# A change to a kernel

A Trainium2 kernel in Tile. Each change is traced through the code before it is run; then its result is given, and at the end why.

## The inputs

From the reference program:

~~~python
D_MODEL = 1024
BATCH = 1
SEQ = 512
DEPTH = 2
GRID_W = 64
CTX_LEN = 256
Q_BLOCK = 128
ROPE_THETA = 10000.0
NORM_EPS = 1e-6
NEG_INF = -1e30
MLA_HEADS = 4
MLA_NOPE = 64
MLA_ROPE = 32
MLA_V = 64
MLA_Q_RANK = 256
MLA_KV_RANK = 128
DIFF_HEADS = 4
DIFF_D = 32
NA_HEADS = 4
NA_D = 64
NA_ROWS = 8
NA_COLS = 16
NA_QCOLS = 16
NA_BAND = 2 * NA_COLS
GQA_HEADS = 4
GQA_KV_HEADS = 2
GQA_D = 64
D_FF = 2816
CONV_W = 3
MIX_SPLITS = (
    MLA_Q_RANK, MLA_KV_RANK, MLA_ROPE,
    DIFF_HEADS * 2 * DIFF_D, DIFF_HEADS * 2 * DIFF_D, DIFF_HEADS * 2 * DIFF_D,
    NA_HEADS * NA_D, NA_HEADS * NA_D, NA_HEADS * NA_D,
    GQA_HEADS * GQA_D, GQA_KV_HEADS * GQA_D, GQA_KV_HEADS * GQA_D,
)
IN_COLS = sum(MIX_SPLITS)
MIX_WIDTH = MLA_HEADS * MLA_V + DIFF_HEADS * 2 * DIFF_D + NA_HEADS * NA_D + GQA_HEADS * GQA_D
kernel_name = 'hybrid_parallel_head_dit_block'
~~~

The reference program's inputs, by name, type and shape:

~~~text
x: float32 [1, 512, 1024]
c: float32 [1, 1024]
ctx: float32 [1, 256, 1024]
c_ctx: float32 [1024]
w_mod: float32 [2, 1024, 6144]
b_mod: float32 [2, 6144]
g_mix: float32 [2, 1024]
w_in: float32 [2, 1024, 2464]
w_out: float32 [2, 1024, 1024]
mla_q_a_g: float32 [2, 256]
mla_w_uq: float32 [2, 256, 384]
mla_kv_a_g: float32 [2, 128]
mla_w_ukv: float32 [2, 128, 512]
mla_q_g: float32 [2, 96]
mla_k_g: float32 [2, 96]
diff_q_g: float32 [2, 32]
diff_k_g: float32 [2, 32]
diff_lq1: float32 [2, 32]
diff_lk1: float32 [2, 32]
diff_lq2: float32 [2, 32]
diff_lk2: float32 [2, 32]
diff_subln_g: float32 [2, 64]
na_q_g: float32 [2, 64]
na_k_g: float32 [2, 64]
na_rpb: float32 [2, 4, 15, 31]
gqa_q_g: float32 [2, 64]
gqa_k_g: float32 [2, 64]
g_ffn: float32 [2, 1024]
w_up: float32 [2, 1024, 5632]
conv_w: float32 [2, 3, 5632]
conv_b: float32 [2, 5632]
w_down: float32 [2, 2816, 1024]
~~~

## The kernel

This version passes the check below.

~~~python
import math
from contextlib import ExitStack
import numpy as np
import concourse.bass as bass
import concourse.tile as tile
from concourse import mybir
from concourse.masks import make_identity
F32 = mybir.dt.float32
F32R = mybir.dt.float32r
AF = mybir.ActivationFunctionType
ALU = mybir.AluOpType
AX = mybir.AxisListType.X
PSUM = bass.MemoryType.PSUM
DRAM = bass.MemoryType.DRAM
P = 128
DM = 1024
NF = 8
TL = 512
TC = 256
T = 768
DEPTH = 2
DFF = 2816
NFF = 22
EPS = 1e-6
GRID = 64
O_CQ, O_CKV, O_KR = 0, 256, 384
O_DQ, O_DK, O_DV = 416, 672, 928
O_NQ, O_NK, O_NV = 1184, 1440, 1696
O_GQ, O_GK, O_GV = 1952, 2208, 2336
G_QA, G_KVA, G_MQ, G_MK = 0, 256, 384, 480
G_DQ, G_DK, G_NQ, G_NK, G_GQ, G_GK = 576, 608, 640, 704, 768, 832
G_LQ1, G_LK1, G_LQ2, G_LK2 = 896, 928, 960, 992
G_TOT = 1024
SC_MLA = 96 ** -0.5
SC_DIFF = 32 ** -0.5
SC_64 = 64 ** -0.5
BAND = (0, 8, 24, 32)
BCLS = (0, 1, 1, 2)
class Gen:
    def __init__(self, it, total):
        self.it, self.total, self.done, self.alive = it, float(total), 0.0, True
    def step(self):
        try:
            self.done += next(self.it) or 0.0
        except StopIteration:
            self.alive = False
    @property
    def frac(self):
        return self.done / self.total
def drain(it):
    for _ in it:
        pass
def weave(*streams):
    gs = [Gen(it, tot) for it, tot in streams]
    while True:
        live = [g for g in gs if g.alive]
        if not live:
            return
        min(live, key=lambda g: g.frac).step()
class Kern:
    def __init__(self, ctx, tc, ins, out):
        self.tc, self.nc, self.i, self.out = tc, tc.nc, ins, out
        self.n = 0
        pool = lambda **k: ctx.enter_context(tc.tile_pool(**k))
        self.cp = pool(name="cp", bufs=1)
        self.big = pool(name="big", bufs=1)
        self.ps = pool(name="ps", bufs=2, space=PSUM)
        self.dr = pool(name="dr", bufs=1, space=DRAM)
        self.dbg = {}
    BUFS = dict(a3=30, w4=13, p3=4, tm=8, tq=30, st=16, pw=3)
    def t(self, tag, shape, dt=F32):
        self.n += 1
        return self.big.tile(shape, dt, tag=tag, name=f"{tag}_{self.n}", bufs=self.BUFS[tag])
    def a3(self, dt=F32):
        return self.t("a3", [P, T], dt)
    def w4(self, dt=F32):
        return self.t("w4", [P, 1024], dt)
    def p3(self, dt=F32):
        return self.t("p3", [P, T], dt)
    def tm(self, dt=F32):
        return self.t("tm", [P, 256], dt)
    def tq(self):
        return self.t("tq", [P, P], F32)
    def st(self, n=16):
        return self.t("st", [P, 16], F32)[:, :n]
    def psum(self, tag, n=512):
        self.n += 1
        bufs = {"s": 2, "pt": 2, "o": 1, "acc": 1}[tag]
        return self.ps.tile([P, 1024 if tag == "s" else 512], F32, tag=tag, name=f"{tag}_{self.n}", bufs=bufs)
    def const(self, name, shape, dt=F32):
        return self.cp.tile(shape, dt, tag=name, name=name)
    def load(self, dst, src):
        self.nc.sync.dma_start(dst, src)
    def split(self, src, hi, lo, hi_eng="act", lo_eng="dve"):
        nc = self.nc
        if hi_eng == "act":
            nc.scalar.activation(hi, src, AF.Copy)
        elif hi_eng == "pool":
            nc.gpsimd.tensor_scalar(hi, src, 1.0, 0.0, op0=ALU.mult, op1=ALU.add)
        else:
            nc.vector.tensor_copy(hi, src)
        e = nc.vector if lo_eng == "dve" else nc.gpsimd
        e.tensor_tensor(lo, src, hi.bitcast(F32), op=ALU.subtract)
    def mm(self, out, lhsT, rhs, start, stop):
        self.nc.tensor.matmul(out, lhsT=lhsT, rhs=rhs, start=start, stop=stop)
    def mm3(self, out, lh, ll, rh, rl, start, stop):
        self.mm(out, lh, rh, start, False)
        self.mm(out, lh, rl, False, False)
        self.mm(out, ll, rh, False, stop)
    def tr(self, out, in_):
        k = in_.shape[0]
        self.nc.tensor.transpose(out, in_, self.ident[:k, :k])
    def rstd(self, ms_sum, inv_n, n):
        nc = self.nc
        m = self.st(n)
        nc.gpsimd.tensor_scalar(m, ms_sum, inv_n, EPS, op0=ALU.mult, op1=ALU.add)
        r = self.st(n)
        nc.gpsimd.tensor_tensor(r, m, self.mhalf[:, :n], op=ALU.pow)
        return r
    def setup(self):
        nc, i = self.nc, self.i
        self.ident = self.const("ident", [P, P])
        make_identity(nc, self.ident)
        self.ones = self.const("ones", [P, 1])
        nc.vector.memset(self.ones, 1.0)
        self.mhalf = self.const("mhalf", [P, 16])
        nc.vector.memset(self.mhalf, -0.5)
        self.pv = self.const("pv", [P, 256])
        self.cv = self.const("cv", [P, 4, 2, 44])
        rows = self.tm()
        self.load(rows, i["prow"])
        pt = self.psum("pt")
        for j in range(2):
            self.tr(pt[:, j * P:(j + 1) * P], rows[:, j * P:(j + 1) * P])
        nc.vector.tensor_copy(self.pv, pt[:, :256])
        cr = self.t("p3", [P, 3, P])
        self.load(cr, i["crow"])
        pt = self.psum("pt")
        for j in range(3):
            self.tr(pt[:, j * P:(j + 1) * P], cr[:, j, :])
        nc.vector.tensor_copy(self.cv.rearrange("p a b c -> p (a b c)"), pt[:, :352])
        self.sc = self.const("sc", [P, 8, 32])
        nc.vector.memset(self.sc, 0.0)
        nc.scalar.activation(self.sc[:, :, 0:2], self.pv[:, 130:146].rearrange("p (s k) -> p k s", s=2), AF.Silu)
        self.mT = [self.const(f"mT{l}", [P, 48, 2]) for l in range(DEPTH)]
        self.aA = [self.const(f"aA{l}", [P, 2, 8, 2]) for l in range(DEPTH)]
        self.xd = self.dr.tile([8, P, T], F32, name="xd")
        self.md = self.dr.tile([8, P, T], F32, name="md")
        self.tabs()
    def tabs(self):
        c = self.const
        self.gqa = c("g_kva", [P, 384])
        self.t_mqn = c("t_mqn", [P, 96])
        self.t_mkt = c("t_mkt", [P, 32])
        self.t_naq = c("t_naq", [P, 64])
        self.t_ctx = c("t_ctx", [P, 2, 96])
        self.t_rp = c("t_rp", [P, 2, 2, 4, 128])
        self.nlam = c("nlam", [P, 1])
    def load_x(self):
        nc = self.nc
        src = []
        for t in (4, 5, 0, 1, 2, 3):
            w = self.w4()
            self.load(w, self.i["x"][t * P:(t + 1) * P, :] if t < 4 else self.i["ctx"][(t - 4) * P:(t - 3) * P, :])
            src.append((t, w))
        src = dict(src)
        self.x = [self.a3() for _ in range(NF)]
        for c0, ts in ((TL, (4, 5)), (0, (0, 1)), (256, (2, 3))):
            for f in range(0, NF, 2):
                pt = self.psum("pt")
                for b in range(2):
                    for k, t in enumerate(ts):
                        self.tr(pt[:, b * 256 + k * P:b * 256 + (k + 1) * P], src[t][:, (f + b) * P:(f + b + 1) * P])
                nc.vector.tensor_copy(self.x[f][:, c0:c0 + 256], pt[:, 0:256])
                nc.scalar.activation(self.x[f + 1][:, c0:c0 + 256], pt[:, 256:512], AF.Copy)
    def mod(self, l, sc):
        nc = self.nc
        acc = self.psum("acc")
        w = self.i["w_mod"][l]
        for k in range(8):
            pcs = []
            for h in range(2):
                t = self.w4()
                self.load(t, w[k * P:(k + 1) * P, sc * 2048 + h * 1024:sc * 2048 + (h + 1) * 1024])
                pcs.append(t)
            for j in range(4):
                nc.tensor.matmul(acc[32 * j:32 * j + 32, :], lhsT=self.sc[:, k, :],
                                 rhs=pcs[j // 2][:, (j % 2) * 512:(j % 2 + 1) * 512],
                                 start=(k == 0), stop=(k == 7), tile_position=(0, 32 * j))
        sb = self.p3()
        nc.scalar.activation(sb[:, :512], acc, AF.Copy)
        pt = self.psum("pt")
        for m in range(4):
            self.tr(pt[:, m * P:(m + 1) * P], sb[:, m * P:(m + 1) * P])
        v = pt.rearrange("p (m j i) -> p j m i", m=4, j=4)[:, :, :, 0:2]
        for j in range(4):
            o = sc * 16 + j * 4
            nc.vector.tensor_tensor(self.mT[l][:, o:o + 4, :], v[:, j], self.pv[:, l * 48 + o:l * 48 + o + 4].unsqueeze(2).to_broadcast([P, 4, 2]), op=ALU.add)
        for which, (need, part, go) in enumerate(((0, 1, 96), (2, 4, 112))):
            if sc == need:
                s = self.mT[l][:, part * 8:part * 8 + 8, :]
                g = self.pv[:, go + l * 8:go + l * 8 + 8].unsqueeze(2).to_broadcast([P, 8, 2])
                nc.vector.scalar_tensor_tensor(self.aA[l][:, which], in0=s, scalar=1.0, in1=g, op0=ALU.add, op1=ALU.mult)
        yield 7000
    def norm(self, l, which, groups, hh, hl):
        nc = self.nc
        sh = self.mT[l][:, which * 24:which * 24 + 8, :]
        a = self.aA[l][:, which]
        for c0, s in groups:
            sl = slice(c0, c0 + 256)
            acc = self.tm()
            nc.scalar.activation(acc, self.x[0][:, sl], AF.Square)
            for f in range(1, NF):
                q = self.tm()
                nc.scalar.activation(q, self.x[f][:, sl], AF.Square)
                nc.vector.tensor_tensor(acc, acc, q, op=ALU.add)
            pt = self.psum("pt")
            for k in range(2):
                nc.tensor.matmul(pt[:, k:k + 1], lhsT=acc[:, k * P:(k + 1) * P], rhs=self.ones, start=True, stop=True)
            ss = self.st(2)
            nc.vector.tensor_copy(ss, pt[:, 0:2])
            r = self.rstd(ss, 1.0 / DM, 2)
            pr = self.psum("pt")
            for k in range(2):
                self.tr(pr[:, k * P:(k + 1) * P], r[:, k:k + 1].to_broadcast([P, P]))
            for f in range(NF):
                u = self.tm()
                nc.vector.tensor_tensor(u, self.x[f][:, sl], pr[:, :256], op=ALU.mult)
                h = self.tm()
                nc.scalar.activation(h, u, AF.Identity, scale=a[:, f, s:s + 1], bias=sh[:, f, s:s + 1])
                self.split(h, hh[f][:, sl], hl[f][:, sl], hi_eng="pool")
    def make_tabs(self, l):
        nc = self.nc
        rope = self.w4()
        self.load(rope[:, :768], self.i["rope"])
        rope = rope[:, :768].rearrange("p (a t d) -> p a t d", a=2, t=4)
        g = self.w4()
        self.load(g, self.i["gains"][l].unsqueeze(0).to_broadcast([P, G_TOT]))
        e = nc.gpsimd
        e.tensor_copy(self.gqa, g[:, 0:384])
        mq, mk = g[:, G_MQ:G_MQ + 96], g[:, G_MK:G_MK + 96]
        self.stt_pool(self.t_mqn[:, :64], mq[:, :64], mk[:, :64], SC_MLA)
        e.tensor_scalar(self.t_mqn[:, 64:96], mq[:, 64:96], SC_MLA, 0.0, op0=ALU.mult, op1=ALU.add)
        e.tensor_copy(self.t_mkt, mk[:, 64:96])
        self.stt_pool(self.t_naq, g[:, G_NQ:G_NQ + 64], g[:, G_NK:G_NK + 64], SC_64)
        e.tensor_scalar(self.t_ctx[:, 0, 0:32], g[:, G_DQ:G_DQ + 32], SC_DIFF, 0.0, op0=ALU.mult, op1=ALU.add)
        e.tensor_scalar(self.t_ctx[:, 0, 32:96], g[:, G_GQ:G_GQ + 64], SC_64, 0.0, op0=ALU.mult, op1=ALU.add)
        e.tensor_copy(self.t_ctx[:, 1, 0:32], g[:, G_DK:G_DK + 32])
        e.tensor_copy(self.t_ctx[:, 1, 32:96], g[:, G_GK:G_GK + 64])
        bc = lambda ap, n: ap.unsqueeze(1).to_broadcast([P, 4, n])
        for qk in range(2):
            for cs in range(2):
                o = self.t_rp[:, qk, cs]
                tail = self.t_mqn[:, 64:96] if qk == 0 else self.t_mkt
                e.tensor_tensor(o[:, :, 0:32], rope[:, cs, :, 0:32], bc(tail, 32), op=ALU.mult)
                e.tensor_tensor(o[:, :, 32:64], rope[:, cs, :, 0:32], bc(self.t_ctx[:, qk, 0:32], 32), op=ALU.mult)
                e.tensor_tensor(o[:, :, 64:128], rope[:, cs, :, 32:96], bc(self.t_ctx[:, qk, 32:96], 64), op=ALU.mult)
        pr = self.st(2)
        tmp = self.tm()
        lq = g[:, G_LQ1:G_LQ1 + 128].rearrange("p (a b c) -> p a b c", a=2, b=2)
        nc.vector.tensor_tensor(tmp[:, :64].rearrange("p (a c) -> p a c", a=2), lq[:, :, 0], lq[:, :, 1], op=ALU.mult)
        nc.vector.tensor_reduce(out=pr, in_=tmp[:, :64].rearrange("p (a c) -> p a c", a=2), axis=AX, op=ALU.add)
        ex = self.st(2)
        nc.scalar.activation(ex, pr, AF.Exp)
        lam_init = 0.8 - 0.6 * math.exp(-0.3 * l)
        nc.vector.tensor_tensor(self.nlam, ex[:, 1:2], ex[:, 0:1], op=ALU.subtract)
        nc.vector.tensor_scalar_add(self.nlam, self.nlam, -lam_init)
    def stt_pool(self, out, a, b, scale):
        e = self.nc.gpsimd
        e.tensor_tensor(out, a, b, op=ALU.mult)
        e.tensor_scalar(out, out, scale, 0.0, op0=ALU.mult, op1=ALU.add)
    def wload(self, src, cols, hi_eng="pool", lo_eng="dve"):
        res = []
        for h in range(2):
            raw, hi, lo = self.w4(), self.w4(F32R), self.w4(F32R)
            v = lambda t: t[:, :4 * cols].rearrange("p (k c) -> p k c", k=4)
            self.load(v(raw), src[h * 512:(h + 1) * 512, :].rearrange("(k p) c -> p k c", p=P))
            self.split(raw[:, :4 * cols], hi[:, :4 * cols], lo[:, :4 * cols], hi_eng, lo_eng)
            res.append((v(hi), v(lo)))
        return res
    def proj_tile(self, w, t, cols, ps):
        sl = slice(t * P, (t + 1) * P)
        for k in range(NF):
            wh, wl = w[k // 4]
            self.mm3(ps, self.hh[k][:, sl], self.hl[k][:, sl], wh[:, k % 4, :cols], wl[:, k % 4, :cols], k == 0, k == NF - 1)
    def rms_heads(self, raw, src, H, d, extra=None):
        nc = self.nc
        sq = self.tm()
        n = H * d
        nc.scalar.activation(sq[:, :n], src, AF.Square)
        ss = self.st(H)
        nc.vector.tensor_reduce(out=ss, in_=sq[:, :n].rearrange("p (h d) -> p h d", h=H), axis=AX, op=ALU.add)
        return ss
    def scale_heads(self, out, in_, r, H, d):
        self.nc.vector.tensor_tensor(out, in_, r.unsqueeze(2).to_broadcast([P, H, d]), op=ALU.mult)
    def rope_pool(self, outs, v, tC, tS, H, d, tmp):
        e = self.nc.gpsimd
        bc = lambda ap: ap.unsqueeze(1).to_broadcast([P, H, d])
        e.tensor_tensor(tmp, v, bc(tS), op=ALU.mult)
        e.tensor_tensor(v, v, bc(tC), op=ALU.mult)
        sw = lambda ap: ap.rearrange("p h (a s e) -> p (h a) s e", a=2, s=2)
        h = H // len(outs)
        for i, o in enumerate(outs):
            g = slice(i * h, (i + 1) * h)
            e.tensor_tensor(sw(o), sw(v[:, g]), sw(tmp[:, g])[:, :, ::-1, :], op=ALU.add)
    def gain_pool(self, v, g, H, d):
        self.nc.gpsimd.tensor_tensor(v, v, g.unsqueeze(1).to_broadcast([P, H, d]), op=ALU.mult)
    def qk_chunk(self, w, H, d, kind, qk, tiles, outs):
        nc = self.nc
        n = H * d
        for t in tiles:
            ps = self.psum("acc")
            self.proj_tile(w, t, n, ps[:, :n])
            outs[t] = self.qk_finish(ps[:, :n], H, d, kind, qk, t)
            yield 2650
    def qk_finish(self, src, H, d, kind, qk, t):
        nc = self.nc
        n = H * d
        nh = n // P
        hp = H // nh
        raw = self.tm()
        nc.scalar.activation(raw[:, :n], src, AF.Copy)
        ss = self.rms_heads(raw, src, H, d)
        r = self.rstd(ss, 1.0 / d, H)
        v = raw[:, :n].rearrange("p (h d) -> p h d", h=H)
        res = [self.tq() for _ in range(nh)]
        o = [x.rearrange("p (h d) -> p h d", h=hp) for x in res]
        if kind == "na" and qk == 1:
            for i in range(nh):
                self.scale_heads(o[i], v[:, i * hp:(i + 1) * hp], r[:, i * hp:(i + 1) * hp], hp, d)
            return res
        self.scale_heads(v, v, r, H, d)
        if kind == "na" or t >= 4:
            co = {"diff": 0, "gqa": 32}.get(kind)
            g = self.t_naq if kind == "na" else self.t_ctx[:, qk, co:co + d]
            for i in range(nh):
                nc.gpsimd.tensor_tensor(o[i], v[:, i * hp:(i + 1) * hp], g.unsqueeze(1).to_broadcast([P, hp, d]), op=ALU.mult)
            return res
        ro = {"diff": 32, "gqa": 64}[kind]
        tmp = self.tm()
        self.rope_pool(o, v, self.t_rp[:, qk, 0, t, ro:ro + d], self.t_rp[:, qk, 1, t, ro:ro + d], H, d,
                       tmp[:, :n].rearrange("p (h d) -> p h d", h=H))
        return res
    def v_split4(self, dst, src):
        nc = self.nc
        s = src.rearrange("p (a b d) -> p a b d", a=2, b=2)
        hi, lo = dst[:, :, 0::3, :], dst[:, :, 1:3, :]
        for a in range(2):
            nc.scalar.activation(hi[:, a], s[:, a], AF.Copy)
            nc.vector.tensor_tensor(lo[:, a], s[:, a], hi[:, a].bitcast(F32), op=ALU.subtract)
    def v_chunk(self, w, outs):
        for t in range(6):
            ps = self.psum("acc")
            self.proj_tile(w, t, 256, ps[:, :256])
            if t % 2 == 0:
                vt = self.w4(F32R)
            d = vt[:, (t % 2) * 512:(t % 2 + 1) * 512].rearrange("p (a s d) -> p a s d", a=2, s=4)
            self.v_split4(d, ps[:, :256])
            outs[t] = d
            yield 2650
    def transpose_split(self, src, b, rows, hi, lo, perm=False):
        nc = self.nc
        lat = [t for t in src if t < 4]
        cx = [t for t in src if t >= 4]
        for ts in (lat, cx):
            if not ts:
                continue
            pt = self.psum("pt")
            for j, t in enumerate(ts):
                self.tr(pt[:rows, j * P:(j + 1) * P], src[t][b][:, :rows])
            n, o = len(ts) * P, ts[0] * P
            if perm and ts is lat:
                for j in range(4):
                    i_ = pt[:rows, :n].rearrange("p (r c) -> p r c", c=GRID)[:, :, 16 * j:16 * j + 16]
                    oh = hi[:rows, j * P:(j + 1) * P].rearrange("p (r c) -> p r c", c=16)
                    ol = lo[:rows, j * P:(j + 1) * P].rearrange("p (r c) -> p r c", c=16)
                    nc.scalar.activation(oh, i_, AF.Copy)
                    nc.vector.tensor_tensor(ol, i_, oh.bitcast(F32), op=ALU.subtract)
            else:
                nc.scalar.activation(hi[:rows, o:o + n], pt[:rows, :n], AF.Copy)
                nc.vector.tensor_tensor(lo[:rows, o:o + n], pt[:rows, :n], hi[:rows, o:o + n].bitcast(F32), op=ALU.subtract)
            yield 110 * len(ts)
    def move(self, dst, src):
        self.nc.sync.dma_start(dst.bitcast(F32), src.bitcast(F32))
    def softmax_tile(self, emit_s, nk, accs=True):
        nc = self.nc
        s = self.psum("s")
        emit_s(s)
        m = self.st(1)
        nc.vector.tensor_reduce(out=m, in_=s[:, :nk], axis=AX, op=ALU.max, negate=True)
        p = self.p3()
        l = self.st(1)
        nc.scalar.activation(p[:, :nk], s[:, :nk], AF.Exp, bias=m, accum_out=l)
        return p, l
    def finish(self, o, N, hb, mix, c0, rs, sub=None, perm_j=None, l_layer=0):
        nc = self.nc
        lb = 64 - hb
        u = self.tm()
        U = u[hb:hb + 64, :N]
        nc.scalar.activation(U, o[lb:lb + 64, :N], AF.Copy)
        nc.vector.tensor_tensor(U, U, o[hb:hb + 64, :N], op=ALU.add)
        nq = N // P
        if sub is not None:
            sq = self.tm()
            nc.scalar.activation(sq[hb:hb + 64, :N], U, AF.Square)
            pt = self.psum("pt")
            for j in range(nq):
                nc.tensor.matmul(pt[:, j:j + 1], lhsT=sq[hb:hb + 64, j * P:(j + 1) * P], rhs=self.ones[hb:hb + 64, :], start=True, stop=True)
            ra = self.st(nq)
            for j in range(nq):
                nc.vector.tensor_copy(ra[:, j:j + 1], rs[j])
            z = self.st(nq)
            nc.vector.tensor_tensor(z, pt[:, :nq], ra, op=ALU.mult)
            nc.vector.tensor_tensor(z, z, ra, op=ALU.mult)
            r = self.rstd(z, 1.0 / 64, nq)
            r2 = self.st(nq)
            nc.gpsimd.tensor_tensor(r2, r, ra, op=ALU.mult)
            rs = [r2[:, j:j + 1] for j in range(nq)]
        pr = self.psum("pt")
        for j in range(nq):
            self.tr(pr[:, j * P:(j + 1) * P], rs[j].to_broadcast([P, P]))
        if perm_j is None:
            dst, a, b = mix[hb:hb + 64, c0:c0 + N], U, pr[hb:hb + 64, :N]
            if sub is not None:
                nc.vector.scalar_tensor_tensor(dst, in0=a, scalar=sub[hb:hb + 64, :], in1=b, op0=ALU.mult, op1=ALU.mult)
            else:
                nc.vector.tensor_tensor(dst, a, b, op=ALU.mult)
        else:
            for j in range(nq):
                jj = perm_j + j
                dst = mix[hb:hb + 64, 0:TL].rearrange("p (r c) -> p r c", c=GRID)[:, :, 16 * jj:16 * jj + 16]
                v = lambda ap: ap[:, j * P:(j + 1) * P].rearrange("p (r c) -> p r c", c=16)
                nc.vector.tensor_tensor(dst, v(U), v(pr[hb:hb + 64, :N]), op=ALU.mult)
    def pt_block(self, ps_list, cols):
        nc = self.nc
        nq = len(ps_list)
        pt = self.psum("pt")
        for a, c in enumerate(cols):
            for j, p in enumerate(ps_list):
                o = (a * nq + j) * P
                self.tr(pt[:, o:o + P], p[:, c:c + P])
        n = len(cols) * nq * P
        w = self.t("pw", [P, 1024], F32R)
        nc.scalar.activation(w[:, 0:n], pt[:, :n], AF.Copy)
        nc.vector.tensor_tensor(w[:, 512:512 + n], pt[:, :n], w[:, 0:n].bitcast(F32), op=ALU.subtract)
        v = lambda t: t.rearrange("p (a q) -> p a q", a=len(cols))
        return v(w[:, 0:n]), v(w[:, 512:512 + n])
    def s_pass(self, s, passes, q0, segs):
        for i, (qa, ka) in enumerate(passes):
            for col, ks, n in segs:
                self.mm(s[:, col:col + n], qa[:, q0:q0 + P], ks(ka), i == 0, i == len(passes) - 1)
    def diff_combine(self, pa, la, pb, lb, nk):
        nc = self.nc
        c = self.st(1)
        nc.vector.reciprocal(c, lb)
        nc.vector.scalar_tensor_tensor(c, in0=la, scalar=self.nlam[:, 0:1], in1=c, op0=ALU.mult, op1=ALU.mult)
        nc.vector.scalar_tensor_tensor(pa[:, :nk], in0=pb[:, :nk], scalar=c[:, 0:1], in1=pa[:, :nk], op0=ALU.mult, op1=ALU.add)
        r = self.st(1)
        nc.vector.reciprocal(r, la)
        return pa, r
    def probs(self, halves, q0, segs, nk):
        res = []
        for passes in halves:
            res.append(self.softmax_tile(lambda s: self.s_pass(s, passes, q0, segs), nk))
        if len(res) == 2:
            return self.diff_combine(*res[0], *res[1], nk)
        p, l = res[0]
        r = self.st(1)
        self.nc.vector.reciprocal(r, l)
        return p, r
    def attn_lat(self, halves, v, hb, mix, sub=None, l=0):
        segs = [(0, lambda k: k[:, 0:512], 512), (512, lambda k: k[:, 512:768], 256)]
        for qp in range(2):
            ps, rs = [], []
            for qi in range(2):
                p, r = self.probs(halves, (2 * qp + qi) * P, segs, T)
                ps.append(p)
                rs.append(r)
                yield 330 * sum(len(h) for h in halves)
            o = self.psum("o")
            for b in range(3):
                hi, lo = self.pt_block(ps, [2 * b * P, (2 * b + 1) * P])
                for a in range(2):
                    kt = 2 * b + a
                    self.mm(o[:, :256], v(kt), hi[:, a, :], kt == 0, False)
                    self.mm(o[:, :256], v(kt), lo[:, a, :], False, kt == 5)
                yield 4 * 110 + 4 * 110
            self.finish(o, 256, hb, mix, qp * 256, rs, sub=sub, l_layer=l)
            yield 250
    def attn_na(self, passes, kT, vb, v, hb, mix, bias):
        bh, bl = bias
        for qp in range(2):
            ps, rs = [], []
            for qi in range(2):
                j = 2 * qp + qi
                bs = BAND[j]
                def emit(s):
                    n = len(passes)
                    for i, (qa, ka) in enumerate(passes):
                        q = qa[:, j * P:(j + 1) * P]
                        band = ka[:, 0:TL].rearrange("p (r c) -> p r c", c=GRID)[:, :, bs:bs + 32]
                        self.mm(s[:, 0:256], q, band, i == 0, False)
                    cl = BCLS[j]
                    self.mm(s[:, 0:256], self.identr, bh[:, cl * 256:(cl + 1) * 256], False, False)
                    self.mm(s[:, 0:256], self.identr, bl[:, cl * 256:(cl + 1) * 256], False, True)
                    for i, (qa, ka) in enumerate(passes):
                        q = qa[:, j * P:(j + 1) * P]
                        self.mm(s[:, 512:768], q, ka[:, TL:T], i == 0, i == n - 1)
                s = self.psum("s")
                emit(s)
                sv = s.rearrange("p (a b) -> p a b", a=2)[:, :, 0:256]
                m = self.st(1)
                nc = self.nc
                nc.vector.tensor_reduce(out=m, in_=sv, axis=mybir.AxisListType.XY, op=ALU.max, negate=True)
                p = self.p3()
                lsum = self.st(1)
                nc.scalar.activation(p[:, :512].rearrange("p (a b) -> p a b", a=2), sv, AF.Exp, bias=m, accum_out=lsum)
                r = self.st(1)
                nc.vector.reciprocal(r, lsum)
                ps.append(p)
                rs.append(r)
                yield 1000
            o = self.psum("o")
            hi, lo = self.pt_block(ps, [256, 384])
            for a in range(2):
                self.mm(o[:, :256], v(4 + a), hi[:, a, :], a == 0, False)
                self.mm(o[:, :256], v(4 + a), lo[:, a, :], False, False)
            yield 880
            hi, lo = self.pt_block(ps, [0, 128])
            for qi in range(2):
                j = 2 * qp + qi
                for a in range(2):
                    q = slice(qi * P, (qi + 1) * P)
                    self.mm(o[:, q], vb(j, a), hi[:, a, q], False, False)
                    self.mm(o[:, q], vb(j, a), lo[:, a, q], False, a == 1 and qi == 1)
            yield 1260
            self.finish(o, 256, hb, mix, 0, rs, perm_j=2 * qp)
            yield 250
    def attn_ctx(self, halves, v, hb, mix, sub=None):
        ps, rs = [], []
        for qi in range(2):
            p, r = self.probs(halves, TL + qi * P, [(0, lambda k: k[:, TL:T], 256)], 256)
            ps.append(p)
            rs.append(r)
            yield 110 * sum(len(h) for h in halves)
        o = self.psum("o")
        hi, lo = self.pt_block(ps, [0, 128])
        for a in range(2):
            self.mm(o[:, :256], v(4 + a), hi[:, a, :], a == 0, False)
            self.mm(o[:, :256], v(4 + a), lo[:, a, :], False, a == 1)
        yield 880
        self.finish(o, 256, hb, mix, TL, rs, sub=sub)
        yield 250
    def spill_mix(self, u, mix, with_ctx):
        n = T if with_ctx else TL
        self.load(self.md[u, :, :n], mix[:, :n])
    def win(self, l, c0, n):
        return self.wload(self.i["w_in"][l][:, c0:c0 + n], n)
    def proj_gqa(self, l, st):
        wq, wk = self.win(l, O_GQ, 256), None
        nc = self.nc
        st["q"], st["k"], st["v"] = {}, {}, {}
        yield from self.qk_chunk(wq, 4, 64, "gqa", 0, self.qtiles(l), st["q"])
        wk = self.win(l, O_GK, 256)
        for t in range(6):
            ps = self.psum("acc")
            self.proj_tile(wk, t, 256, ps[:, :256])
            if t % 2 == 0:
                vt = self.w4(F32R)
            d = vt[:, (t % 2) * 512:(t % 2) * 512 + 384].rearrange("p (g s d) -> p g s d", g=2, s=3)
            sv = ps[:, P:2 * P].rearrange("p (g d) -> p g d", g=2)
            nc.scalar.activation(d[:, :, 0], sv, AF.Copy)
            nc.scalar.activation(d[:, :, 2], sv, AF.Copy)
            nc.vector.tensor_tensor(d[:, :, 1], sv, d[:, :, 0].bitcast(F32), op=ALU.subtract)
            st["v"][t] = d
            st["k"][t] = self.qk_finish(ps[:, :P], 2, 64, "gqa", 1, t)
            yield 2650
        A, B = self.a3(F32R), self.a3(F32R)
        yield from self.transpose_split(st["k"], 0, P, A, B)
        st["kd"], st["kl"] = [], []
        for g in range(2):
            kd, kl = self.a3(F32R), self.a3(F32R)
            for h in range(2):
                self.move(kd[64 * h:64 * h + 64], A[64 * g:64 * g + 64])
                self.move(kl[64 * h:64 * h + 64], B[64 * g:64 * g + 64])
            st["kd"].append(kd)
            st["kl"].append(kl)
        yield from self.q_stack(l, st, 0)
    def qtiles(self, l):
        return list(range(6)) if l == 0 else list(range(4))
    def nq(self, l):
        return T if l == 0 else TL
    def q_stack(self, l, st, u, perm=False):
        A, B = self.a3(F32R), self.a3(F32R)
        yield from self.transpose_split(st["q"], u, P, A, B, perm=perm)
        n = self.nq(l)
        q0, q1 = self.a3(F32R), self.a3(F32R)
        self.move(q0[0:64, :n], A[0:64, :n])
        self.move(q0[64:128, :n], B[0:64, :n])
        self.move(q1[0:64, :n], B[64:128, :n])
        self.move(q1[64:128, :n], A[64:128, :n])
        st["qs", u] = (q0, q1)
    def attn_gqa(self, l, st, u):
        mix = self.a3()
        for h in range(2):
            q, kd, kl = st["qs", u][h], st["kd"][u], st["kl"][u]
            hb = 64 * h
            halves = [[(q, kd), (q[hb:hb + 64], kl[hb:hb + 64])]]
            v = lambda kt: st["v"][kt][:, u, h:h + 2, :].rearrange("p s d -> p (s d)")
            yield from self.attn_lat(halves, v, hb, mix)
            if l == 0:
                yield from self.attn_ctx(halves, v, hb, mix)
        self.spill_mix(6 + u, mix, l == 0)
    def proj_diff(self, l, st):
        w = self.win(l, O_DQ, 256)
        st["q"], st["k"], st["v"] = {}, {}, {}
        yield from self.qk_chunk(w, 8, 32, "diff", 0, self.qtiles(l), st["q"])
        w = self.win(l, O_DK, 256)
        yield from self.qk_chunk(w, 8, 32, "diff", 1, range(6), st["k"])
        w = self.win(l, O_DV, 256)
        yield from self.v_chunk(w, st["v"])
        yield from self.diff_stack(l, st, 0)
    def diff_stack(self, l, st, u):
        qa, qb = self.a3(F32R), self.a3(F32R)
        yield from self.transpose_split(st["q"], u, P, qa, qb)
        ka, kb = self.a3(F32R), self.a3(F32R)
        yield from self.transpose_split(st["k"], u, P, ka, kb)
        n = self.nq(l)
        st["s", u] = []
        for h in range(4):
            q, k = self.a3(F32R), self.a3(F32R)
            r = slice(32 * h, 32 * h + 32)
            for i, (a, b) in enumerate(((qa, ka), (qa, kb), (qb, ka))):
                self.move(q[32 * i:32 * i + 32, :n], a[r, :n])
                self.move(k[32 * i:32 * i + 32], b[r])
            st["s", u].append((q, k))
        yield 0
    def attn_diff(self, l, st, u):
        mix = self.a3()
        sub = self.pv[:, 146 + l:147 + l]
        for h in range(2):
            halves = []
            for s in range(2):
                q, k = st["s", u][2 * h + s]
                halves.append([(q[:96], k[:96])])
            v = lambda kt: st["v"][kt][:, u, 2 * h:2 * h + 2, :].rearrange("p s d -> p (s d)")
            yield from self.attn_lat(halves, v, 64 * h, mix, sub=self.gsub)
            if l == 0:
                yield from self.attn_ctx(halves, v, 64 * h, mix, sub=self.gsub)
        self.spill_mix(2 + u, mix, l == 0)
    def proj_na(self, l, st):
        w = self.win(l, O_NQ, 256)
        st["q"], st["k"], st["v"] = {}, {}, {}
        yield from self.qk_chunk(w, 4, 64, "na", 0, self.qtiles(l), st["q"])
        w = self.win(l, O_NK, 256)
        yield from self.qk_chunk(w, 4, 64, "na", 1, range(6), st["k"])
        w = self.win(l, O_NV, 256)
        yield from self.v_chunk(w, st["v"])
        st["vb"] = {}
        for j in range(4):
            vt = self.w4(F32R)
            for a in range(2):
                d = vt[:, a * 512:(a + 1) * 512]
                for r in range(4):
                    row = 4 * a + r
                    s = st["v"][row // 2].rearrange("p a s d -> p (a s d)")
                    p0 = (row % 2) * 64 + BAND[j]
                    self.move(d[32 * r:32 * r + 32, :], s[p0:p0 + 32, :])
                st["vb"][j, a] = d.rearrange("p (a s d) -> p a s d", a=2, s=4)
        yield from self.na_stack(l, st, 0)
    def na_stack(self, l, st, u):
        yield from self.q_stack(l, st, u, perm=True)
        A, B = self.a3(F32R), self.a3(F32R)
        yield from self.transpose_split(st["k"], u, P, A, B)
        kd = []
        for h in range(2):
            k = self.a3(F32R)
            for i in range(2):
                self.move(k[64 * i:64 * i + 64], A[64 * h:64 * h + 64])
            kd.append(k)
        st["ks", u] = (kd, B)
    def na_bias(self, l, h):
        nc = self.nc
        raw = self.a3()
        v = raw.rearrange("p (c k) -> p c k", c=3)
        for r in range(8):
            self.load(v[16 * r:16 * r + 16], self.i["rpbx"][l, h, :, :, 7 - r:15 - r, :].rearrange("c q a b -> q c (a b)"))
        mask = self.a3()
        self.load(mask, self.i["namask"])
        nc.gpsimd.tensor_tensor(raw, raw, mask, op=ALU.add)
        hi, lo = self.a3(F32R), self.a3(F32R)
        self.split(raw, hi, lo, hi_eng="pool")
        return hi, lo
    def attn_na_unit(self, l, st, u):
        mix = self.a3()
        for h in range(2):
            bias = self.na_bias(l, 2 * u + h)
            q = st["qs", u][h]
            kd, kl = st["ks", u][0][h], st["ks", u][1]
            hb = 64 * h
            passes = [(q, kd), (q[hb:hb + 64], kl[hb:hb + 64])]
            pick = lambda t: t[:, u, 2 * h:2 * h + 2, :].rearrange("p s d -> p (s d)")
            v = lambda kt: pick(st["v"][kt])
            vb = lambda j, a: pick(st["vb"][j, a])
            yield from self.attn_na(passes, None, vb, v, hb, mix, bias)
            if l == 0:
                yield from self.attn_ctx([passes], v, hb, mix)
        self.spill_mix(4 + u, mix, l == 0)
    def proj_mla(self, l, st):
        nc = self.nc
        w = self.win(l, O_CQ, 256)
        cq = {}
        for t in self.qtiles(l):
            ps = self.psum("acc")
            self.proj_tile(w, t, 256, ps[:, :256])
            cq[t] = self.low_rank(ps, 256, 0)
            yield 2650
        st["cq"] = []
        for b in range(2):
            A, B = self.a3(F32R), self.a3(F32R)
            yield from self.transpose_split(cq, b, P, A, B)
            st["cq"].append((A, B))
        w = self.win(l, O_CKV, 160)
        ckv, st["kr"], st["krs"] = {}, {}, {}
        for t in range(6):
            ps = self.psum("acc")
            self.proj_tile(w, t, 160, ps[:, :160])
            ckv[t] = self.low_rank(ps, 128, 256)
            keep = self.t("kr", [P, 33])
            kr = self.st2()
            nc.scalar.activation(kr[:, 0:32], ps[:, 128:160], AF.Copy)
            nc.scalar.activation(kr[:, 32:64], ps[:, 128:160], AF.Square, accum_out=keep[:, 32:33])
            if t >= 4:
                nc.gpsimd.tensor_tensor(keep[:, 0:32], kr[:, 0:32], self.t_mkt, op=ALU.mult)
            else:
                self.rope_pool([keep[:, 0:32].unsqueeze(1)], kr[:, 0:32].unsqueeze(1), self.t_rp[:, 1, 0, t, 0:32],
                               self.t_rp[:, 1, 1, t, 0:32], 1, 32, kr[:, 64:96].unsqueeze(1))
            st["kr"][t] = keep
            yield 2650
        A, B = self.a3(F32R), self.a3(F32R)
        yield from self.transpose_split(ckv, 0, P, A, B)
        st["ckv"] = (A, B)
        yield from self.mla_unit(l, st, 0)
    def st2(self):
        return self.tq()
    def low_rank(self, ps, n, go):
        nc = self.nc
        sq, ss = self.tm(), self.st(1)
        nc.scalar.activation(sq[:, :n], ps[:, :n], AF.Square, accum_out=ss)
        r = self.rstd(ss, 1.0 / n, 1)
        res = [self.tq() for _ in range(n // P)]
        for b, o in enumerate(res):
            c = b * P
            nc.vector.scalar_tensor_tensor(o, in0=ps[:, c:c + P], scalar=r[:, 0:1], in1=self.gqa[:, go + c:go + c + P], op0=ALU.mult, op1=ALU.mult)
        return res
    def mla_unit(self, l, st, u):
        nc = self.nc
        wq = []
        for k in range(2):
            pass
        raw, hi, lo = self.w4(), self.w4(F32R), self.w4(F32R)
        v3 = lambda t: t[:, :384].rearrange("p (k c) -> p k c", k=2)
        self.load(v3(raw), self.i["w_uq"][l][:, u * 192:(u + 1) * 192].rearrange("(k p) c -> p k c", p=P))
        self.load(raw[:, 384:640], self.i["w_ukv"][l][:, u * 256:(u + 1) * 256])
        self.split(raw[:, :640], hi[:, :640], lo[:, :640], "pool")
        qh, ql = v3(hi), v3(lo)
        kh, kl = hi[:, 384:640], lo[:, 384:640]
        qn = {}
        for t in self.qtiles(l):
            sl = slice(t * P, (t + 1) * P)
            ps = self.psum("acc")
            for k in range(2):
                ch, cl = st["cq"][k]
                self.mm3(ps[:, :192], ch[:, sl], cl[:, sl], qh[:, k, :], ql[:, k, :], k == 0, k == 1)
            raw = self.tm()
            nc.scalar.activation(raw[:, :192], ps[:, :192], AF.Copy)
            ss = self.rms_heads(raw, ps[:, :192], 2, 96)
            r = self.rstd(ss, 1.0 / 96, 2)
            v = raw[:, :192].rearrange("p (h d) -> p h d", h=2)
            self.scale_heads(v, v, r, 2, 96)
            res = [self.tq() for _ in range(2)]
            tmp = self.tm()[:, :128].rearrange("p (a h d) -> p a h d", a=2, h=2)
            if t < 4:
                tail = v[:, :, 64:96]
                for cs in range(2):
                    nc.gpsimd.tensor_tensor(tmp[:, cs], tail, self.t_rp[:, 0, cs, t, 0:32].unsqueeze(1).to_broadcast([P, 2, 32]), op=ALU.mult)
            for h in range(2):
                if t >= 4:
                    nc.gpsimd.tensor_tensor(res[h][:, 0:96], v[:, h], self.t_mqn, op=ALU.mult)
                else:
                    nc.gpsimd.tensor_tensor(res[h][:, 0:64], v[:, h, 0:64], self.t_mqn[:, 0:64], op=ALU.mult)
                    sw = lambda ap: ap.rearrange("p (a s e) -> p a s e", a=2, s=2)
                    nc.gpsimd.tensor_tensor(sw(res[h][:, 64:96]), sw(tmp[:, 0, h]), sw(tmp[:, 1, h])[:, :, ::-1, :], op=ALU.add)
            qn[t] = res
            yield 630
        st["mq", u] = []
        for h in range(2):
            A, B = self.a3(F32R), self.a3(F32R)
            yield from self.transpose_split(qn, h, 96, A, B)
            st["mq", u].append((A, B))
        kn, st["v", u] = {}, {}
        ch, cl = st["ckv"]
        for t in range(6):
            sl = slice(t * P, (t + 1) * P)
            ps = self.psum("acc")
            self.mm3(ps[:, :256], ch[:, sl], cl[:, sl], kh, kl, True, True)
            pv = ps[:, :256].rearrange("p (h s d) -> p h s d", h=2, s=2)
            sq = self.tm()
            nc.scalar.activation(sq[:, :P].rearrange("p (h d) -> p h d", h=2), pv[:, :, 0], AF.Square)
            ss = self.st(2)
            nc.vector.tensor_reduce(out=ss, in_=sq[:, :P].rearrange("p (h d) -> p h d", h=2), axis=AX, op=ALU.add)
            keep = st["kr"][t]
            nc.vector.tensor_scalar_add(ss, ss, keep[:, 32:33])
            r = self.rstd(ss, 1.0 / 96, 2)
            kn[t] = [self.tq() for _ in range(2)]
            for h in range(2):
                nc.scalar.activation(kn[t][h][:, 0:64], pv[:, h, 0], AF.Copy, scale=r[:, h:h + 1])
                nc.gpsimd.tensor_tensor(kn[t][h][:, 64:96], keep[:, 0:32], r[:, h:h + 1].to_broadcast([P, 32]), op=ALU.mult)
            if t % 2 == 0:
                vt = self.w4(F32R)
            d = vt[:, (t % 2) * 512:(t % 2) * 512 + 256].rearrange("p (s d) -> p s d", s=4)
            nc.scalar.activation(d[:, 0::3], pv[:, :, 1], AF.Copy)
            nc.vector.tensor_tensor(d[:, 1:3], pv[:, :, 1], d[:, 0::3].bitcast(F32), op=ALU.subtract)
            st["v", u][t] = d
            yield 330
        st["mk", u] = []
        for h in range(2):
            A, B = self.a3(F32R), self.a3(F32R)
            yield from self.transpose_split(kn, h, 96, A, B)
            st["mk", u].append((A, B))
    def attn_mla(self, l, st, u):
        mix = self.a3()
        for h in range(2):
            qh, ql = st["mq", u][h]
            kh, kl = st["mk", u][h]
            halves = [[(qh[:96], kh[:96]), (qh[:96], kl[:96]), (ql[:96], kh[:96])]]
            v = lambda kt: st["v", u][kt][:, 2 * h:2 * h + 2, :].rearrange("p s d -> p (s d)")
            yield from self.attn_lat(halves, v, 64 * h, mix)
            if l == 0:
                yield from self.attn_ctx(halves, v, 64 * h, mix)
        self.spill_mix(u, mix, l == 0)
    def accumulate(self, l, part, wts, acts, cols):
        nc = self.nc
        tags = ("o", "acc", "pt", "pt")
        for c0, n, s in cols:
            for f in range(NF):
                ps = self.psum(tags[f % 4])
                K = len(wts)
                for k in range(K):
                    wh, wl = wts[k]
                    ah, al = acts[k]
                    fs = slice(f * P, (f + 1) * P)
                    self.mm3(ps[:, :n], wh[:, fs], wl[:, fs], ah[:, c0:c0 + n], al[:, c0:c0 + n], k == 0, k == K - 1)
                g = self.mT[l][:, part * 8 + f, s:s + 1]
                nc.vector.scalar_tensor_tensor(self.x[f][:, c0:c0 + n], in0=ps[:, :n], scalar=g, in1=self.x[f][:, c0:c0 + n], op0=ALU.mult, op1=ALU.add)
                yield K * 3 * 0.425 * max(n, 256)
    def krow(self, src, k, hi_eng="pool", lo_eng="dve"):
        raw, hi, lo = self.w4(), self.w4(F32R), self.w4(F32R)
        self.load(raw, src[k * P:(k + 1) * P, :])
        self.split(raw, hi, lo, hi_eng, lo_eng)
        return hi, lo
    def load_mix(self, u, with_ctx):
        n = T if with_ctx else TL
        raw, hi, lo = self.a3(), self.a3(F32R), self.a3(F32R)
        self.load(raw[:, :n], self.md[u, :, :n])
        self.split(raw[:, :n], hi[:, :n], lo[:, :n], "pool")
        return hi, lo
    def out_part(self, l, us, cols):
        for u0 in range(0, len(us), 2):
            pair = us[u0:u0 + 2]
            acts = [self.load_mix(u, l == 0) for u in pair]
            wts = [self.krow(self.i["w_out"][l], u) for u in pair]
            yield from self.accumulate(l, 2, wts, acts, cols)
    def up_w(self, l, tile_):
        raw, hi, lo = self.w4(), self.w4(F32R), self.w4(F32R)
        v = lambda t: t.rearrange("p (k c) -> p k c", k=8)
        self.load(v(raw), self.i["w_up"][l][:, tile_ * P:(tile_ + 1) * P].rearrange("(k p) c -> p k c", p=P))
        self.split(raw, hi, lo, "act", "dve")
        return v(hi), v(lo)
    def up_tile(self, l, w, ti, segs):
        nc = self.nc
        wh, wl = w
        s = self.psum("s")
        for c0, n in segs:
            for k in range(NF):
                self.mm3(s[:, c0:c0 + n], wh[:, k], wl[:, k], self.hh[k][:, c0:c0 + n], self.hl[k][:, c0:c0 + n], k == 0, k == NF - 1)
        N = sum(n for _, n in segs)
        cv = lambda a: self.cv[:, a, l, ti:ti + 1]
        y = self.p3()
        nc.scalar.activation(y[:, :N], s[:, :N], AF.Identity, scale=cv(1), bias=cv(3))
        for c0, n in segs:
            nc.vector.scalar_tensor_tensor(y[:, c0 + 1:c0 + n], in0=s[:, c0:c0 + n - 1], scalar=cv(0), in1=y[:, c0 + 1:c0 + n], op0=ALU.mult, op1=ALU.add)
            nc.vector.scalar_tensor_tensor(y[:, c0:c0 + n - 1], in0=s[:, c0 + 1:c0 + n], scalar=cv(2), in1=y[:, c0:c0 + n - 1], op0=ALU.mult, op1=ALU.add)
        return y, N
    def ffn(self, l):
        nc = self.nc
        segs = [(TL, TC), (0, TL)] if l == 0 else [(0, TL)]
        CH = 3
        cols_in = [(TL, TC, 1), (0, TL, 0)] if l == 0 else [(0, TL, 0)]
        cols_last = [(TL, TC, 1), (0, 256, 0), (256, 256, 0)] if l == 0 else [(0, 256, 0), (256, 256, 0)]
        chunks = [list(range(i, min(i + CH, NFF))) for i in range(0, NFF, CH)]
        pend = None
        ups = {}
        prep = lambda i: ups.__setitem__(i, (self.up_w(l, i), self.up_w(l, NFF + i)))
        prep(0)
        for ci, ch in enumerate(chunks):
            acts, wts = [], []
            for n_, i in enumerate(ch):
                if i + 1 < NFF:
                    prep(i + 1)
                wa, wg = ups.pop(i)
                ya, N = self.up_tile(l, wa, i, segs)
                yg, _ = self.up_tile(l, wg, NFF + i, segs)
                nc.scalar.activation(yg[:, :N], yg[:, :N], AF.Silu)
                nc.vector.tensor_tensor(yg[:, :N], yg[:, :N], ya[:, :N], op=ALU.mult)
                hi, lo = self.a3(F32R), self.a3(F32R)
                self.split(yg[:, :N], hi[:, :N], lo[:, :N], "pool")
                acts.append((hi, lo))
                if n_ == 0 and pend is not None:
                    drain(self.accumulate(l, 5, *pend, cols_in))
                    pend = None
                wts.append(self.krow(self.i["w_down"][l], i, "act"))
            pend = (wts, acts)
        drain(self.accumulate(l, 5, *pend, cols_last))
    def body(self):
        nc, i = self.nc, self.i
        self.setup()
        self.BUFS["kr"] = 6
        self.identr = self.const("identr", [P, P], F32R)
        nc.vector.tensor_copy(self.identr, self.ident)
        drain(self.mod(0, 0))
        self.load_x()
        self.make_tabs(0)
        for l in range(DEPTH):
            self.layer(l)
        self.store()
    def layer(self, l):
        nc, i = self.nc, self.i
        with_ctx = l == 0
        lam_init = 0.8 - 0.6 * math.exp(-0.3 * l)
        self.gsub = self.const(f"gsub{l}", [P, 1])
        nc.vector.tensor_scalar_mul(self.gsub, self.pv[:, 146 + l:147 + l], 1.0 - lam_init)
        if l > 0:
            self.make_tabs(l)
        self.hh = [self.a3(F32R) for _ in range(NF)]
        self.hl = [self.a3(F32R) for _ in range(NF)]
        self.norm(l, 0, [(TL, 1), (0, 0), (256, 0)], self.hh, self.hl)
        for f in range(NF):
            n = T if with_ctx else TL
            self.load(self.xd[f, :, :n], self.x[f][:, :n])
        G, D, N, M = {}, {}, {}, {}
        drain(self.proj_gqa(l, G))
        def chain(*g):
            for x in g:
                yield from x
        weave((chain(self.attn_gqa(l, G, 0), self.q_stack(l, G, 1), self.attn_gqa(l, G, 1)), 40000),
              (self.proj_diff(l, D), 48000))
        if l == 0:
            mods = chain(self.mod(0, 1), self.mod(0, 2))
        else:
            mods = iter(())
        weave((chain(self.attn_diff(l, D, 0), self.diff_stack(l, D, 1), self.attn_diff(l, D, 1)), 45000),
              (self.proj_na(l, N), 48000), (mods, 14000))
        weave((chain(self.attn_na_unit(l, N, 0), self.na_stack(l, N, 1), self.attn_na_unit(l, N, 1)), 32000),
              (self.proj_mla(l, M), 40000))
        self.x = [self.a3() for _ in range(NF)]
        n = T if with_ctx else TL
        for f in range(NF):
            self.load(self.x[f][:, :n], self.xd[f, :, :n])
        cols = [(TL, TC, 1), (0, TL, 0)] if with_ctx else [(0, TL, 0)]
        weave((chain(self.attn_mla(l, M, 0), self.mla_unit(l, M, 1), self.attn_mla(l, M, 1)), 45000),
              (self.out_part(l, [2, 3, 4, 5, 6, 7], cols), 48000))
        cols = [(TL, TC, 1), (0, 256, 0), (256, 256, 0)] if with_ctx else [(0, 256, 0), (256, 256, 0)]
        drain(self.out_part(l, [0, 1], cols))
        self.hh = [self.a3(F32R) for _ in range(NF)]
        self.hl = [self.a3(F32R) for _ in range(NF)]
        grp = [(TL, 1), (0, 0), (256, 0)] if with_ctx else [(0, 0), (256, 0)]
        self.norm(l, 1, grp, self.hh, self.hl)
        if l + 1 < DEPTH:
            for sc in range(3):
                drain(self.mod(l + 1, sc))
        self.ffn(l)
    def store(self):
        nc = self.nc
        for t in range(4):
            for h in range(2):
                pt = self.psum("pt")
                for b in range(4):
                    self.tr(pt[:, b * P:(b + 1) * P], self.x[h * 4 + b][:, t * P:(t + 1) * P])
                o = self.p3()
                if h == 0:
                    nc.vector.tensor_copy(o[:, :512], pt)
                else:
                    nc.scalar.activation(o[:, :512], pt, AF.Copy)
                self.load(self.out[t * P:(t + 1) * P, h * 512:(h + 1) * 512], o[:, :512])
def _tables():
    def ang(rot):
        nf = rot // 4
        inv = np.power(np.float32(10000.0), -np.arange(nf, dtype=np.float32) / np.float32(nf)).astype(np.float32)
        t = np.arange(TL)
        ar = (t // GRID).astype(np.float32)[:, None] * inv
        ac = (t % GRID).astype(np.float32)[:, None] * inv
        return np.concatenate([ar, ar, ac, ac], axis=-1)
    res = np.zeros((P, 2, 4, 96), np.float32)
    for d, o in ((32, 0), (64, 32)):
        a = ang(d)
        sgn = np.repeat(np.array([1, -1, 1, -1], np.float32), d // 4)
        res[:, 0, :, o:o + d] = np.cos(a).reshape(4, P, d).transpose(1, 0, 2)
        res[:, 1, :, o:o + d] = (np.sin(a) * sgn).reshape(4, P, d).transpose(1, 0, 2)
    return res
def _mask():
    m = np.zeros((P, 3, 8, 32), np.float32)
    for cl, j in ((0, 0), (1, 1), (2, 3)):
        for c in range(16):
            q = 16 * j + c
            ws = min(max(q - 8, 0), GRID - 16)
            k = BAND[j] + np.arange(32)
            bad = (k < ws) | (k >= ws + 16)
            for r in range(8):
                m[r * 16 + c, cl][:, bad] = -1e30
    return m.reshape(P, 768)
def _layout(inp):
    a = {k: np.ascontiguousarray(v) for k, v in inp.items()}
    L = DEPTH
    prow = np.zeros((256, P), np.float32)
    prow[0:96] = a["b_mod"].reshape(96, P)
    prow[96:112] = a["g_mix"].reshape(16, P)
    prow[112:128] = a["g_ffn"].reshape(16, P)
    prow[130:138] = a["c"].reshape(8, P)
    prow[138:146] = a["c_ctx"].reshape(8, P)
    prow[146:148] = np.concatenate([a["diff_subln_g"]] * 2, axis=1)
    crow = np.zeros((384, P), np.float32)
    crow[:352] = np.concatenate([a["conv_w"].transpose(1, 0, 2), a["conv_b"][None]], axis=0).reshape(352, P)
    gains = np.concatenate([a[n] for n in ("mla_q_a_g", "mla_kv_a_g", "mla_q_g", "mla_k_g", "diff_q_g", "diff_k_g",
                                           "na_q_g", "na_k_g", "gqa_q_g", "gqa_k_g", "diff_lq1", "diff_lk1",
                                           "diff_lq2", "diff_lk2")], axis=1)
    idx = np.zeros((3, 16, 32), np.int64)
    for cl, dlt in enumerate((0, -8, -16)):
        idx[cl] = np.clip(dlt + np.arange(32)[None, :] - np.arange(16)[:, None] + 15, 0, 30)
    rpbx = np.ascontiguousarray(a["na_rpb"][:, :, :, idx].transpose(0, 1, 3, 4, 2, 5))
    return {
        "x": a["x"][0], "ctx": a["ctx"][0],
        "prow": np.ascontiguousarray(prow.reshape(2, P, P).transpose(1, 0, 2).reshape(P, 256)),
        "crow": np.ascontiguousarray(crow.reshape(3, P, P).transpose(1, 0, 2)),
        "gains": np.ascontiguousarray(gains), "rpbx": rpbx,
        "rope": _tables().reshape(P, 768), "namask": _mask(),
        "w_mod": a["w_mod"], "w_in": a["w_in"], "w_out": a["w_out"], "w_uq": a["mla_w_uq"], "w_ukv": a["mla_w_ukv"],
        "w_up": a["w_up"], "w_down": a["w_down"],
    }
def kernel(**inputs):
    import concourse.bacc as _bacc
    from concourse.bass_utils import run_bass_kernel_spmd as _run
    nc = _bacc.Bacc("TRN2", target_bir_lowering=False, num_devices=1)
    arrays, aps = {}, {}
    for name, v in _layout(inputs).items():
        arrays[f"in_{name}"] = np.ascontiguousarray(v)
        aps[name] = nc.dram_tensor(f"in_{name}", v.shape, F32, kind="ExternalInput").ap()
    out = nc.dram_tensor("out_0", (TL, DM), F32, kind="ExternalOutput").ap()
    with tile.TileContext(nc) as tc:
        with ExitStack() as ctx:
            Kern(ctx, tc, aps, out).body()
    r = _run(nc, [arrays], core_ids=[0])
    return r.results[0]["out_0"].reshape(1, TL, DM)
~~~

## The check

Each version is built for the chip and then run in the instruction-level simulator with its race detector on. The run must end, and the outputs must be finite and agree with the reference within bounds. A version can fail by a data race, a semaphore race, a deadlock, NaN or inf, wrong values, a read of memory that it has not written, or a refusal by the build. The simulator fills memory that was never written with NaN and refuses most reads of bytes that still belong to an earlier tile. Tile gives a tile its slot at its first write; tiles of one tag take their slots in the order in which the code first writes them, while other ready work may be reordered; a deadlock over slots is found when the kernel is built. The race detector takes semaphore waits and drains, with what follows from them, as order. Queue order serves between TensorE's matmuls and transposes, except in the row-tile case below; on another engine it does not order a compute instruction's write after an earlier compute instruction's read, whatever the distance. It also counts as data races, when nothing orders them, two engines on one PSUM bank and 32-partition quadrant, reads included; two matmuls from different row tiles of one tiling mode into one bank and quadrant; and two Pool instructions in which different Q7 cores both read or both write the same 16 partitions, the cores being counted from each operand's start partition. A wait on an engine's compute instruction covers its earlier compute instructions. Most reads of SBUF or PSUM bytes last written under another tensor's name are refused, padding included.

## Change 1, to the kernel above

~~~diff
--- before.py
+++ after.py
@@ -67,7 +67,7 @@
         self.ps = pool(name="ps", bufs=2, space=PSUM)
         self.dr = pool(name="dr", bufs=1, space=DRAM)
         self.dbg = {}
-    BUFS = dict(a3=30, w4=13, p3=4, tm=8, tq=30, st=16, pw=3)
+    BUFS = dict(a3=32, w4=11, p3=4, tm=10, tq=30, st=16, pw=3)
     def t(self, tag, shape, dt=F32):
         self.n += 1
         return self.big.tile(shape, dt, tag=tag, name=f"{tag}_{self.n}", bufs=self.BUFS[tag])
~~~

### Trace

1. The diff has one hunk, the `BUFS` line.
 - `a3`: 30 to 32 slots of [P, 768] F32, 3072 bytes per partition.
 - `w4`: 13 to 11 slots of [P, 1024], 4096 bytes.
 - `tm`: 8 to 10 slots of [P, 256], 1024 bytes.
 - No instruction, shape, index, PSUM tag or `p3`/`tq`/`st`/`pw` count changes.

2. Space: +2·3072 + 2·1024 = +8192 and −2·4096 = −8192. The net is exactly 0 bytes per partition, and each slot is a multiple of 128 bytes, so padding adds nothing. The pool is as large as before.

3. `a3` and `tm` only grow. A tile that found a slot before finds one now, and no wait is added on those tags. The question is whether 11 `w4` slots make a cycle.

4. Start-up. `mod` holds two pieces at a time, `load_x` six tiles, `make_tabs` two (`rope`, `g`). `wload` writes raw, hi, lo twice; raw0 is dead once lo0 is made, so its peak is hi0, lo0, raw1, hi1, lo1 = 5, then 4. `proj_gqa` ends at 4 weights + 3 V tiles = 7. All are below 11.

5. First weave: 3 GQA V tiles stay live, since `attn_lat` reads `v(kt)` for kt 0 to 5. `proj_diff` adds at most 5 in `wload` (8), and in `v_chunk` 4 weights + 3 `vt` = 7, giving 10.

6. Second weave: 3 diff V tiles stay live. `proj_na` reaches 3+4+3 = 10 in `v_chunk`. Could `mod`, with 2 more, land there and make 12? `mod` yields once, 7000 of 14000. The first call runs after `proj_na`'s first tile: 3+4+2 = 9. The second needs both other streams past 0.5; `proj_na` stands at 9·2650/48000 = 0.497, then at 10·2650/48000 = 0.552, in its K chunk with four weight tiles live: again 9. So the two never meet in `v_chunk`. The `vb` loop, with V weights dead, needs 3+3+4 = 10.

7. Third weave: NA seems to hold 3 V and 4 `vb` tiles, and `wload` in `proj_mla` would make 7+5 = 12. That would be fatal if all were live, because later `st` and `tm` tiles of `attn_na` queue behind `low_rank`'s.

8. Correction to step 7: `attn_na` and `attn_ctx` call only `v(4 + a)`, the third `vt`. The first two are read only by `self.move(d[32 * r:32 * r + 32, :], s[p0:p0 + 32, :])`, with `row // 2` from 0 to 3, all before this weave. NA therefore holds 1+4 = 5. CQ and CKV loads make 5+5 = 10; `mla_unit` then has hi, lo and 3 `vt`, also 10.

9. Fourth weave: `attn_mla` holds 3, `out_part` at most 5 (two `krow`s): 8. In `mla_unit(1)` the unit-0 V tiles have had their last read; hi, lo, 3 `vt` + 5 = 10. The last `out_part` needs 5 beside dead tiles.

10. `ffn` is the tight place. Code order at i = 3: `ups[3]` has 4, `pend` weights 6, `prep(4)` needs up to 5, 15 in all. That already exceeded the old 13, so the passing kernel waits for slots here, and what frees them must be followed.
 - i = 2: 4 (`ups[2]`) + 4 (`wts`) + hi, lo, raw = 11; the next hi waits for `up_tile` of 2, which needs only `s`, `p3` and already loaded weights. Four slots return. `krow` of 2 then fits: 4+4+3 = 11.
 - i = 3: 6+4 = 10, raw takes the 11th, hi waits for `up_tile` of 3, whose weights are loaded. Afterwards 6 + hi, lo + raw, hi, lo = 11, an exact fit.
 - `krow` of 3: 6 + 4 + raw = 11; its hi waits for `drain(self.accumulate(l, 5, *pend, cols_in))`, written earlier and using only loaded `pend` weights, acts and PSUM. Six slots return.

11. Could that accumulate be held by `a3`? x, `hh`, `hl` take 24, `pend` acts 6, and hi, lo of i = 3 fill 32; no `a3` wait precedes it. `ya`/`yg` take two of four `p3`, freed by the split. A middle chunk repeats this: at i = 4, 4+2+5 = 11. The last chunk, i = 21 alone, calls no `prep`: 4+6+raw = 11, and the accumulate frees the rest. No cycle closes.

12. Reuse order is Tile's by slot release; bank use, Pool partitions and values stay as they were, and no tile is read before its own writes. Forecast: a pass. The riskiest access is the last lo of `prep(4)` in the 11th slot, closed by `ya, N = self.up_tile(l, wa, i, segs)` and its `wg` twin, which free four slots without needing a new `w4` tile.

Verdict before the run: it passes the check (chance of passing: 88 in 100).

### Result

The version passed the check.

## Why change 1 passed

A near version deadlocked:

~~~text
DeadlockException: Deadlock detected!
Tile a3_2387_9166 (needed by I-9168, InstTensorScalarPtr from kernel.py::99) is waiting for a slot of tag 'a3' of pool 'big' (bufs=28); all of that tag's slots are held by a3_1721_6485, a3_1722_6486, a3_1723_6487, a3_1724_6488, a3_1725_6489, a3_1726_6490, a3_1727_6491, a3_1728_6492, a3_2181_8267, a3_2182_8268, a3_2183_8269, a3_2184_8270, a3_2185_8271, a3_2186_8272, a3_2187_8273, a3_2188_8274, a3_2189_8275, a3_2190_8276, a3_2191_8277, a3_2192_8278, a3_2193_8279, a3_2194_8280, a3_2195_8281, a3_2196_8282, a3_2357_8898, a3_2358_8899, a3_2372_9032, a3_2373_9033.
[cut]
~~~

From that version to this one:

~~~diff
--- before.py
+++ after.py
@@ -68,5 +68,5 @@
         self.dr = pool(name="dr", bufs=1, space=DRAM)
         self.dbg = {}
-    BUFS = dict(a3=28, w4=11, p3=6, tm=10, tq=30, st=16, pw=3)
+    BUFS = dict(a3=32, w4=11, p3=4, tm=10, tq=30, st=16, pw=3)
     def t(self, tag, shape, dt=F32):
         self.n += 1
~~~

The count that matters is in `ffn`. `x`, `self.hh` and `self.hl` hold 8 + 8 + 8 = 24 `a3` slots. Each trip's `hi, lo = self.a3(F32R), self.a3(F32R)` adds two, kept, for every full chunk, until `drain(self.accumulate(l, 5, *pend, cols_in))`, which reads all of a chunk's pairs. With `CH = 3`, a full chunk needs 24 + 6 = 30 slots before its accumulate can finish.

The near version had `a3=28`. Its message lists exactly that: 8 tiles from `a3_1721_6485`, 16 from `a3_2181_8267`, and the pairs `a3_2357_8898`/`a3_2358_8899` and `a3_2372_9032`/`a3_2373_9033`. The waiting `a3_2387_9166`, needed by an `InstTensorScalarPtr` (likely the Pool `hi` of `split`), is the third pair's first tile. The held pairs are freed only by an accumulate that needs it.

With `a3=32` the three pairs fit, and so does the next chunk's first pair, written before the drain. `w4=11` stands in both versions and the printed part of the message names only `a3`. In `ffn`, `p3=4` suffices: `ya` and `yg` take two.

The deciding rule comes from the message and the code: a tag's live tiles cannot exceed its `bufs` if their release needs a further tile of that tag.

On a chip. No chip run of this version is shown, and a pass in the simulator leaves that open.

The trace in hindsight. The forecast was right. Steps 10 and 11 decided it: they follow the `w4` waits in `ffn` to releases that need no new `w4` tile, and count `a3` as 24 + 6 + 2 = 32. Step 3 closes `a3` against the passing `a3=30`, which holds 24 + 6 = 30 and so a whole chunk; the trace does not state that 30 is the least that lets a chunk's accumulate run. The result settles the doubt whether 11 `w4` slots close a cycle at build: they do not. Steps 7 and 8 raised and closed a possible 12 in the third weave, by the reads `v(4 + a)`; the pass agrees.

To carry over. When slot counts are traded between tags, count for each tag the tiles that must be live together before the first instruction that frees any of them; here that is 24 plus two per tile of a chunk for `a3`, and for `w4` each full point must be followed to a release that needs no new `w4` tile.
